# A change to a kernel

A Trainium2 kernel in Tile. Each change is traced through the code before it is run; then its result is given, and at the end why.

## The inputs

From the reference program:

~~~python
D_MODEL = 1024
BATCH = 1
SEQ = 512
DEPTH = 2
HEAD_DIM = 64
MIX_WIDTH = D_MODEL
FOX_HEADS = MIX_WIDTH // (4 * HEAD_DIM)
MOBA_HEADS = MIX_WIDTH // (4 * HEAD_DIM)
RWKV_HEADS = MIX_WIDTH // (2 * HEAD_DIM)
FOX_WIDTH = FOX_HEADS * HEAD_DIM
MOBA_WIDTH = MOBA_HEADS * HEAD_DIM
RWKV_WIDTH = RWKV_HEADS * HEAD_DIM
RWKV_DECAY_LORA = 64
RWKV_ICLR_LORA = 64
RWKV_GATE_LORA = 160
RWKV_GN_EPS = 64e-5
FOX_IN = 3 * FOX_WIDTH + FOX_HEADS
MOBA_IN = 3 * MOBA_WIDTH
RWKV_IN = 3 * RWKV_WIDTH + RWKV_DECAY_LORA + RWKV_ICLR_LORA + RWKV_GATE_LORA
IN_WIDTH = FOX_IN + MOBA_IN + RWKV_IN
FOX_QBLOCK = 128
MOBA_BLOCK = 256
MOBA_TOPK = 3
MOBA_QCHUNK = 32
ROPE_THETA = 500000.0
ROPE_DIM = HEAD_DIM // 4
FFN_DIM = 2816
MEM_LEN = 256
XATTN_HEADS = 4
XATTN_HEAD_DIM = 128
XATTN_WIDTH = XATTN_HEADS * XATTN_HEAD_DIM
NORM_EPS = 1e-6
kernel_name = 'hybrid_fox_rwkv7_moba_macaron'
~~~

The reference program's inputs, by name, type and shape:

~~~text
x: float32 [1, 512, 1024]
mem: float32 [1, 256, 1024]
positions: int32 [1, 512]
ffn1_norm: float32 [2, 1024]
ffn1_w_in: float32 [2, 1024, 5632]
ffn1_w_out: float32 [2, 2816, 1024]
mix_norm: float32 [2, 1024]
mix_w_in: float32 [2, 1024, 3364]
mix_w_out: float32 [2, 1024, 1024]
fox_f_bias: float32 [2, 4]
fox_q_gain: float32 [2, 64]
fox_k_gain: float32 [2, 64]
moba_q_gain: float32 [2, 64]
moba_k_gain: float32 [2, 64]
rwkv_mu: float32 [2, 1824]
rwkv_w0: float32 [2, 512]
rwkv_w2: float32 [2, 64, 512]
rwkv_a0: float32 [2, 512]
rwkv_a2: float32 [2, 64, 512]
rwkv_g2: float32 [2, 160, 512]
rwkv_k_k: float32 [2, 512]
rwkv_k_a: float32 [2, 512]
rwkv_r_k: float32 [2, 8, 64]
rwkv_ln_w: float32 [2, 512]
rwkv_ln_b: float32 [2, 512]
xattn_norm: float32 [2, 1024]
xattn_mem_norm: float32 [2, 1024]
xattn_w_q: float32 [2, 1024, 512]
xattn_w_kv: float32 [2, 1024, 1024]
xattn_q_gain: float32 [2, 128]
xattn_k_gain: float32 [2, 128]
xattn_w_out: float32 [2, 512, 1024]
ffn2_norm: float32 [2, 1024]
ffn2_w_in: float32 [2, 1024, 5632]
ffn2_w_out: float32 [2, 2816, 1024]
~~~

## The kernel

This version passes the check below. Parts that the changes do not touch are left out, as marked.

~~~python
import numpy as np
import concourse.bass as bass
from concourse import mybir
from concourse.masks import make_identity
F32 = mybir.dt.float32
F32R = mybir.dt.float32r
BF16 = mybir.dt.bfloat16
I32 = mybir.dt.int32
AF = mybir.ActivationFunctionType
ALU = mybir.AluOpType
AX = mybir.AxisListType
PSUM = bass.MemoryType.PSUM
P = 128
D = 1024
KC = D // P
# ... lines 16 to 23 stand in the diff
Z_LO = Z_R + 3 * 512
DECAY = float(np.exp(-0.5))
GN_EPS = 64e-5
INV_FREQ = [1.0, 0.1939227432012558, 0.03760603070259094, 0.007292664609849453, 0.0014142135623842478,
            0.00027424818836152554, 5.3182957344688475e-05, 1.0313385246263351e-05]
TWO_PI = 2 * np.pi
MAGIC = 1.5 * 2.0 ** 23
SAFE_PI = float(np.nextafter(np.float32(np.pi), np.float32(0)))
def _pi_parts():
# ... lines 33 to 36 left out
_INS = ['x', 'mem', 'positions', 'ffn1_norm', 'ffn1_w_in', 'ffn1_w_out', 'mix_norm', 'mix_w_in', 'mix_w_out',
        'fox_f_bias', 'fox_q_gain', 'fox_k_gain', 'moba_q_gain', 'moba_k_gain',
# ... lines 39 to 41 left out
H = (slice(0, 64), slice(64, 128))
def c3(ap):
    return ap.rearrange("p (c t) -> p c t", c=8)
def f32(ap):
    return ap.bitcast(F32)
class TagPool:
    def __init__(self, pool, bufs):
        self.pool, self.bufs = pool, bufs
    def tile(self, shape, dtype, name, tag):
        return self.pool.tile(shape, dtype, name=name, tag=tag, bufs=self.bufs.get(tag, 1))
class Trunk:
# ... lines 53 to 67 left out
    def split(self, v, gain=None):
# ... lines 69 to 74 left out
        nc.scalar.activation(hv, v, AF.Copy)
# ... lines 76 to 78 left out
        mm = self.nc.tensor.matmul
        mm(ps, lh, rh, start=start, stop=False)
        mm(ps, lh, rl, start=False, stop=False)
        mm(ps, ll, rh, start=False, stop=stop)
    def setup(self, const):
        nc, ins = self.nc, self.ins
        self.ident = const.tile([P, P], F32, name="ident")
# ... lines 86 to 88 left out
        rows = [('ffn1_norm', 8), ('mix_norm', 8), ('xattn_norm', 8), ('xattn_mem_norm', 8), ('ffn2_norm', 8),
# ... lines 90 to 99 left out
    def load_params(self, pool, pspool):
        nc, ins = self.nc, self.ins
        n = self.nparam
        for l in range(DEPTH):
            st = pool.tile([P, P], F32, name="pstage", tag="pstage")
# ... lines 105 to 120 left out
    def par(self, name, l, i=0):
        o = self.poff[name] + i
        return self.params[:, l, o:o + 1]
# ... lines 124 to 134 left out
        ps = pspool.tile([P, 512], F32, name="psx", tag="st")
# ... lines 136 to 143 left out
    def norm_chunk(self, m, pspool):
# ... lines 145 to 153 left out
        sq = pool.tile([P, S], F32, name="sq", tag="sq")
# ... lines 155 to 158 left out
        ps = pspool.tile([P, 512], F32, name="psx", tag="st")
# ... lines 160 to 173 left out
        self.nc.gpsimd.tensor_tensor(out, in_, self.mhalf.to_broadcast(list(in_.shape)), op=ALU.pow)
    def project_out(self, pspool, chunks, w, coef, after=None):
# ... lines 176 to 179 left out
            ps = pspool.tile([P, 512], F32, name="acc", tag="acc")
# ... lines 181 to 190 left out
        after = None
# ... lines 192 to 199 left out
                        ps = ap.tile([P, 512], F32, name="acc", tag="acc")
# ... lines 201 to 227 left out
        ps = pspool.tile([P, 512], F32, name="psx", tag="st")
# ... lines 229 to 234 left out
    def make_masks(self, const, tmp):
# ... lines 236 to 238 left out
        self.blk = const.tile([P, P], F32, name="blk")
# ... lines 240 to 245 left out
        self.gmask = const.tile([P, 2, 64], F32, name="gmask")
# ... lines 247 to 252 left out
        t1 = tmp.tile([P, 64], F32, name="lmask1", tag="lmask1", bufs=1)
        for h in range(4):
# ... lines 255 to 257 left out
            nc.gpsimd.affine_select(out=t1[r, c], in_=self.ones[r, :32], pattern=[[1, 32]], compare_op=ALU.is_ge,
                                    fill=0.0, base=-16, channel_multiplier=0)
            nc.gpsimd.affine_select(out=self.lmask[r, c], in_=t1[r, c], pattern=[[0, 32]], compare_op=ALU.is_ge,
                                    fill=0.0, base=15, channel_multiplier=-1)
        self.id64 = const.tile([P, 64], F32, name="id64")
# ... lines 263 to 287 left out
        d = self.dpar = const.tile([P, DEPTH, 13], F32, name="dpar")
# ... lines 289 to 295 left out
    def rope_tables(self, const, pool, pspool):
# ... lines 297 to 299 left out
        pf = pool.tile([NT, P], F32, name="posf", tag="posf")
        nc.vector.tensor_copy(pf, pi)
        ps = pspool.tile([P, 512], F32, name="psx", tag="st")
# ... lines 303 to 308 left out
        k = pool.tile([P, NT, 8], F32, name="kk", tag="kr")
        r = pool.tile([P, 2, NT, 8], F32, name="rr", tag="rr")
        nc.vector.tensor_scalar(k, ang, 1.0 / TWO_PI, MAGIC, op0=ALU.mult, op1=ALU.add)
        nc.vector.tensor_scalar(k, k, MAGIC, None, op0=ALU.subtract)
        src = ang
        for c in PI_PARTS:
            nc.vector.scalar_tensor_tensor(r[:, 0], k, -c, src, op0=ALU.mult, op1=ALU.add)
            src = r[:, 0]
        nc.vector.tensor_scalar(r[:, 1], r[:, 0], TWO_PI / 4, None, op0=ALU.add)
        nc.vector.tensor_scalar(k, r[:, 1], TWO_PI / 2, None, op0=ALU.is_gt)
        nc.vector.scalar_tensor_tensor(r[:, 1], k, -TWO_PI, r[:, 1], op0=ALU.mult, op1=ALU.add)
# ... lines 320 to 323 left out
        for i in range(2):
            c = slice(8 * i, 8 * i + 8)
            nc.vector.tensor_copy(self.sc[:, 0, :, c], sc[:, 1])
            nc.vector.tensor_scalar(self.sc[:, 1, :, c], sc[:, 0], 2.0 * i - 1, None, op0=ALU.mult)
    def zproj(self, pspool, wh, wl, m):
        ps = pspool.tile([P, 512], F32, name="acc", tag="acc")
# ... lines 330 to 332 left out
    def shift(self, ps, m, mu, out):
        nc = self.nc
        z = self.rw.tile([P, S + 1], F32, name="zt", tag="zt")
        nc.gpsimd.memset(z[:m, 0:1], 0.0)
        nc.vector.tensor_tensor(z[:m, 1:], ps[:m], self.rsb[:m], op=ALU.mult)
        nc.gpsimd.tensor_tensor(out, z[:m, 0:S], z[:m, 1:], op=ALU.subtract)
        nc.vector.scalar_tensor_tensor(out, out, mu, z[:m, 1:], op0=ALU.mult, op1=ALU.add)
    def rwkv_prep(self, l, ap, rp, at, ab):
        nc, rw = self.nc, self.rw
        w = self.ins['mix_w_in'][l]
        self.tw = rw.tile([P, S], F32, name="tw", tag="tw")
        ps = self.zproj(ap, *self.weights(w[:, Z_LO:Z_LO + P]), P)
        self.shift(ps, P, self.par('rwkv_mu', l, 12), self.tw)
        nc.scalar.activation(self.tw[0:64], self.tw[0:64], AF.Tanh)
        self.gs = []
        for i, m in ((0, P), (1, 32)):
            g = rw.tile([P, S], F32, name=f"gs{i}", tag=f"gs{i}")
            if i == 0:
                ps = self.zproj(ap, *self.weights(w[:, Z_LO + P:Z_LO + 256]), P)
            else:
                ps = self.zproj(ap, *self.weights(w[:, Z_LO + 256:Z_LO + 288], w[:, 768:772]), 36)
                self.fox_gates(l, ps, rp, at, ab)
            self.shift(ps, m, self.par('rwkv_mu', l, 13 + i)[:m], g[:m])
            nc.scalar.activation(g[:m], g[:m], AF.Tanh, scale=0.5)
            nc.vector.tensor_scalar(g[:m], g[:m], 0.5, 0.5, op0=ALU.mult, op1=ALU.add)
            self.gs.append(g)
    def fox_gates(self, l, ps, rp, at, ab):
        nc, rw = self.nc, self.rw
        fb = rw.tile([P, 1], F32, name="fb", tag="fb")
        with nc.allow_non_contiguous_dma(reason="four biases"):
            nc.scalar.dma_start(fb[32:36, :], self.ins['fox_f_bias'][l].unsqueeze(1))
# ... lines 364 to 370 stand in the diff
        nc.vector.tensor_copy(f, pf[:, :16])
        e = rw.tile([P, 16], F32, name="fe", tag="fe")
        nc.vector.scalar_tensor_tensor(e, f, -1.0, f, op0=ALU.mult, op1=ALU.min)
        nc.scalar.activation(e, e, AF.Exp)
        q = rw.tile([P, 16], F32, name="fq", tag="fq")
        nc.vector.tensor_scalar(q, e, 2.0, None, op0=ALU.add)
        nc.vector.reciprocal(q, q)
        nc.vector.tensor_tensor(e, e, q, op=ALU.mult)
        t2 = rw.tile([P, 16], F32, name="ft", tag="ft")
        nc.vector.tensor_tensor(t2, e, e, op=ALU.mult)
        nc.vector.tensor_scalar(q, t2, 1.0 / 15, None, op0=ALU.mult)
        for d in (13, 11, 9, 7, 5, 3):
            nc.vector.scalar_tensor_tensor(q, q, 1.0 / d, t2, op0=ALU.add, op1=ALU.mult)
# ... lines 384 to 390 stand in the diff
                                 start=u == 0, stop=u == t)
        cp = rw.tile([P, 3, 16], BF16, name="cp", tag="cp")
        nc.vector.tensor_copy(f, pc[:, :16])
        for i in range(3):
            nc.vector.tensor_copy(cp[:, i], f)
            if i < 2:
                nc.vector.tensor_tensor(f, f, cp[:, i], op=ALU.subtract)
        src = cp.rearrange("p i (t a h) -> p i t a h", t=NT, a=2)
        for dst, o, sg in ((self.cq, 0, 1.0), (self.ck, 3, -1.0)):
            pd = ab.tile([P, 2, 512], F32, name="sp", tag="sp")
            for a in range(2):
                tb = at.tile([P, NT, P], F32, name="p", tag="p" if a == 0 else "pT")
                nc.gpsimd.memset(tb, 1.0)
                for i in range(3):
                    nc.vector.tensor_scalar(tb.rearrange("p t (h c) -> p t h c", h=2)[:, :, :, o + i], src[:, i, :, a, :], sg, None,
                                            op0=ALU.mult)
                for t in range(NT):
                    nc.tensor.transpose(pd[:, a, t * P:(t + 1) * P], tb[:, t], self.ident)
            nc.vector.tensor_copy(dst, pd)
    def rwkv_z(self, l, hp, ap):
        w, rw = self.ins['mix_w_in'][l], self.rw
        krv = []
        for i, nm in ((1, "k"), (0, "r"), (2, "v")):
            c = Z_R + i * 512 + hp * P
            pz = self.zproj(ap, *self.weights(w[:, c:c + P]), P)
            out = rw.tile([P, S], F32, name="z" + nm, tag="z" + nm)
# ... lines 417 to 430 stand in the diff
        nc.scalar.dma_start(lw[0:64, :], self.ins['rwkv_w2'][l][:, ch])
        nc.scalar.dma_start(lw[64:128, :], self.ins['rwkv_a2'][l][:, ch])
# ... lines 433 to 448 stand in the diff
        Dt = rw.tile([P, 8, 65], F32, name="Dt", tag="Dt")
        nc.gpsimd.memset(Dt[:, :, 0:1], 1.0)
        nc.scalar.activation(Dt[:, :, 1:65], c3(L), AF.Exp)
        Di = rw.tile([P, S], F32, name="Di", tag="Di")
# ... lines 453 to 502 stand in the diff
        A = rw.tile([64, 16, 16], F32, name="A16", tag="A16")
        for q in range(4):
            d = slice(16 * q, 16 * q + 16)
            nc.sync.dma_start(A[d], scA.rearrange("h c s t -> (h c) s t")[:, d, d])
        I = rw.tile([64, 16, 16], F32, name="P16", tag="P16")
        tmp = rw.tile([64, 16, 16], F32, name="T16", tag="V2")
        nc.vector.tensor_copy(I, self.id16[0:64])
        for u in range(15, 0, -1):
            n = 16 - u
            nc.vector.tensor_tensor(tmp[:, 0:u, 0:n], A[:, 0:u, u:u + 1].to_broadcast([64, u, n]),
                                    I[:, u:u + 1, u:16].to_broadcast([64, u, n]), op=ALU.mult)
            nc.vector.tensor_tensor(I[:, 0:u, u:16], I[:, 0:u, u:16], tmp[:, 0:u, 0:n], op=ALU.subtract)
        for q in range(4):
            d = slice(16 * q, 16 * q + 16)
            nc.sync.dma_start(scP.rearrange("h c s t -> (h c) s t")[:, d, d], I[d])
        Pf = st["Pf"] = rw.tile([P, 8, 64], F32, name="Pf", tag="Pf")
# ... lines 519 to 543 stand in the diff
        for h in range(2):
            nc.gpsimd.tensor_tensor(A1[H[h]], G[H[h], h], self.lmask[H[h]].unsqueeze(1).to_broadcast([64, 8, 64]), op=ALU.mult)
        p0 = ps()
        for c in range(8):
            for h in range(2):
# ... lines 549 to 560 stand in the diff
                b0 = slice(64 * h, 64 * h + 32)
                mm(p3[b0, c, 0:32], Pf[b0, c, 0:32], V1[b0, c, 0:32], start=True, stop=True)
        p2 = ps()
        for c in range(8):
            for h in range(2):
                mm(p2[H[h], c, :], V1[H[h], c, :], Pf[H[h], c, :], start=True, stop=True)
        for h in range(2):
# ... lines 568 to 573 stand in the diff
            b0, b1 = slice(64 * h, 64 * h + 32), slice(64 * h + 32, 64 * h + 64)
# ... lines 575 to 651 stand in the diff
        nc.vector.tensor_scalar(var, var, 1.0 / 64, GN_EPS, op0=ALU.mult, op1=ALU.add)
        self.rsqrt(var, var)
        nc.vector.tensor_tensor(yc, yc, var.unsqueeze(2).to_broadcast([P, 8, 64]), op=ALU.mult)
        pyt = ps(1)[:, 0, :]
        for t in range(NT):
# ... lines 657 to 667 stand in the diff
            pss = [ap.tile([P, 512], F32, name="acc", tag="acc") for _ in range(2)]
            for t in range(NT):
                o = pss[t // 2][:, (t % 2) * 256:(t % 2) * 256 + 256]
                for i, (wh, wl) in enumerate(parts):
                    for kk in range(4):
                        k = 4 * i + kk
                        a, b = self.xh[:, k, t * P:(t + 1) * P], self.xl[:, k, t * P:(t + 1) * P]
                        mm = self.nc.tensor.matmul
                        mm(o, a, wh[:, kk, :], start=k == 0, stop=False)
                        mm(o, b, wh[:, kk, :], start=False, stop=False)
                        mm(o, a, wl[:, kk, :], start=False, stop=k == KC - 1)
            for t in range(NT):
                sink(t, pss[t // 2][:, (t % 2) * 256:(t % 2) * 256 + 256], u * 256, (u + 1) * 256)
    def values(self, l, col, ap, vt):
        def sink(t, ps, lo, hi):
            self.nc.scalar.activation(vt[:, t, :], ps, AF.Copy, scale=self.rs[:, t:t + 1])
        self.ztok(self.ins['mix_w_in'][l], col, (2,), ap, sink)
    def heads(self, w, col, u, ap, at, ab, dst, d, gain, pre=None):
        nc = self.nc
        n = NT * 256 // d
        q = at.tile([P, NT, 256], F32, name="p", tag="p")
        def sink(t, ps, lo, hi):
            nc.scalar.activation(q[:, t, :], ps, AF.Copy, scale=self.rs[:, t:t + 1])
        self.ztok(w, col, (u,), ap, sink)
        def finish():
            sq = at.tile([P, NT, 256], F32, name="pT", tag="pT")
            self.head_rms(at, q.rearrange("p t (h d) -> p (t h) d", d=d), sq.rearrange("p t (h d) -> p (t h) d", d=d), n, d)
            if pre is not None:
                pre(q, sq)
            ps = ab.tile([P, 2, 512], F32, name="sp", tag="sp")
            for a in range(2):
                for t in range(NT):
                    nc.tensor.transpose(ps[:, a, t * P:(t + 1) * P], q[:, t, a * P:(a + 1) * P], self.ident)
            if gain is None:
                nc.vector.tensor_copy(dst, ps)
            else:
                nc.scalar.activation(dst, ps, AF.Copy, scale=gain)
        return finish
    def head_rms(self, at, q3, sq3, n, d):
        nc = self.nc
        nc.gpsimd.tensor_tensor(sq3, q3, q3, op=ALU.mult)
        r = at.tile([P, 16], F32, name="hr", tag="hr")
        nc.vector.tensor_reduce(r[:, :n], sq3, axis=AX.X, op=ALU.add)
        nc.vector.tensor_scalar(r[:, :n], r[:, :n], 1.0 / d, EPS, op0=ALU.mult, op1=ALU.add)
        self.rsqrt(r[:, :n], r[:, :n])
        nc.vector.tensor_tensor(q3, q3, r[:, :n].unsqueeze(2).to_broadcast([P, n, d]), op=ALU.mult)
    def rope(self, l, i):
        nc = self.nc
        def pre(q, tmp):
            nc.vector.tensor_tensor(q.rearrange("p t (h d) -> p (t h) d", d=64), q.rearrange("p t (h d) -> p (t h) d", d=64),
                                    self.gm[:, i, :].unsqueeze(1).to_broadcast([P, 16, 64]), op=ALU.mult)
            x = q.rearrange("p t (h d) -> p t h d", d=64)[:, :, :, 0:16]
            m = tmp.rearrange("p t (i h d) -> p i t h d", i=4, d=16)
            c, s = (self.sc[:, j].unsqueeze(2).to_broadcast([P, NT, 4, 16]) for j in range(2))
            nc.vector.tensor_tensor(m[:, 0], x, c, op=ALU.mult)
            nc.vector.tensor_tensor(m[:, 1, :, :, 0:8], x[:, :, :, 8:16], s[:, :, :, 0:8], op=ALU.mult)
            nc.vector.tensor_tensor(m[:, 1, :, :, 8:16], x[:, :, :, 0:8], s[:, :, :, 8:16], op=ALU.mult)
            nc.vector.tensor_tensor(x, m[:, 0], m[:, 1], op=ALU.add)
        return pre
    def softmax_pt(self, at, bp, sp, n, scale=1.0):
# ... lines 728 to 732 left out
        sm = at.tile([P, 2], F32, name="sm", tag="sm")
# ... lines 734 to 737 left out
        pt = bp.tile([P, 2, 512], F32, name="sp", tag="sp")
# ... lines 739 to 747 left out
    def causal(self, at, bp, qT, kT, vt, t, pr, out, fox):
        nc = self.nc
        mm = nc.tensor.matmul
        n = (t + 1) * P
        tq = slice(t * P, n)
        sp = bp.tile([P, 2, 512], F32, name="sp", tag="sp")
        for h in range(2):
            mm(sp[:, h, :n], qT[H[h], pr, tq], kT[H[h], pr, :n], start=True, stop=False)
        if fox:
            for h in range(2):
                r = slice(64 * h, 64 * h + 6)
                mm(sp[:, h, :n], self.cq[r, pr, tq], self.ck[r, pr, :n], start=False, stop=False)
        for h in range(2):
            mm(sp[:, h, tq], self.identb, self.maskb, start=False, stop=True)
        pT = self.softmax_pt(at, bp, sp, n)
        po = bp.tile([P, 2, 512], F32, name="sp", tag="sp")[:, 0] if bp.bufs.get("po") is None else \
            bp.tile([P, 512], F32, name="po", tag="po")
        for h in range(2):
            c = slice((2 * pr + h) * 64, (2 * pr + h + 1) * 64)
            for j in range(t + 1):
                mm(po[H[h], :P], vt[:, j, c], pT[:, h, j, :], start=j == 0, stop=j == t)
        out(po[:, :P])
# ... lines 770 to 773 left out
    def mem_kv(self, l, kv, at, bp):
        nc = self.nc
        self.mkT = kv.tile([P, 4, 256], F32, name="mkT", tag="mkT")
        self.mv = kv.tile([P, 2, 512], F32, name="mv", tag="mv")
# ... lines 778 to 783 left out
        sq = mtk[:, 1, 0]
# ... lines 785 to 788 left out
        for k in range(0, KC, 2):
            ps = bp.tile([P, 512], F32, name="acc", tag="acc")
# ... lines 791 to 793 left out
            for i in range(2):
                g = self.par('xattn_mem_norm', l, k + i)
                src = ps[:, i * 256:(i + 1) * 256]
# ... lines 797 to 800 left out
        for u in range(4):
            ps = bp.tile([P, 512], F32, name="acc", tag="acc")
            parts = [self.weights(w[512 * i:512 * i + 512, u * 256:(u + 1) * 256]) for i in range(2)]
            for t in range(2):
                for i, (wh, wl) in enumerate(parts):
                    for kk in range(4):
                        k = 4 * i + kk
                        self.three(ps[:, t * 256:(t + 1) * 256], mh[:, k, t * P:(t + 1) * P], ml[:, k, t * P:(t + 1) * P],
                                   wh[:, kk, :], wl[:, kk, :], k == 0, k == KC - 1)
            dst = kt if u < 2 else self.mv
            for t in range(2):
                nc.scalar.activation(dst[:, t, (u % 2) * 256:(u % 2) * 256 + 256], ps[:, t * 256:(t + 1) * 256], AF.Copy,
                                     scale=ms[:, t:t + 1])
        for t in range(2):
            self.head_rms(at, kt[:, t, :].rearrange("p (h d) -> p h d", h=4),
                          mtk[:, 1, 1, t * 512:(t + 1) * 512].rearrange("p (h d) -> p h d", h=4), 4, P)
            ps = bp.tile([P, 512], F32, name="acc", tag="acc")
            for h in range(4):
                nc.tensor.transpose(ps[:, h * P:(h + 1) * P], kt[:, t, h * P:(h + 1) * P], self.ident)
            nc.vector.tensor_scalar(self.mkT[:, :, t * P:(t + 1) * P], ps.rearrange("p (h k) -> p h k", h=4),
                                    self.par('xattn_k_gain', l), None, op0=ALU.mult)
    def xattn(self, l, xp, bp):
        nc = self.nc
        mm = nc.tensor.matmul
        oh = xp.tile([P, 4, S], F32R, name="oh", tag="oh")
        ol = xp.tile([P, 4, S], F32R, name="ol", tag="ol")
        qTs, fin = [], []
        for u in range(2):
            qTs.append(xp.tile([P, 2, S], F32, name="xqT", tag="xqT"))
            fin.append(self.heads(self.ins['xattn_w_q'][l], 0, u, bp, xp, bp, qTs[u], P, self.par('xattn_q_gain', l)))
        for u in range(2):
            fin[u]()
            for t in range(NT):
                tq = slice(t * P, (t + 1) * P)
                sp = bp.tile([P, 2, 512], F32, name="sp", tag="sp")
                for i in range(2):
                    mm(sp[:, i, :256], qTs[u][:, i, tq], self.mkT[:, 2 * u + i, :], start=True, stop=True)
                pT = self.softmax_pt(xp, bp, sp, 256, scale=P ** -0.5)
                po = bp.tile([P, 512], F32, name="po", tag="po")
                for i in range(2):
                    h = 2 * u + i
                    for j in range(2):
                        mm(po[:, i * P:(i + 1) * P], self.mv[:, j, h * P:(h + 1) * P], pT[:, i, j, :], start=j == 0, stop=j == 1)
                src = po[:, :256].rearrange("p (h q) -> p h q", h=2)
                o = oh[:, 2 * u:2 * u + 2, tq]
                nc.scalar.activation(o, src, AF.Copy)
                nc.vector.tensor_tensor(ol[:, 2 * u:2 * u + 2, tq], src, f32(o), op=ALU.subtract)
        return oh, ol
    def mixer_and_xattn(self, l):
# ... lines 850 to 854 left out
        xt = self.xp.tile([P, KC, S], F32, name="qkT", tag="x")
        fq, fk, mq, mk = (xt[:, 2 * i:2 * i + 2, :] for i in range(4))
        with sb("raw") as raw:
            fv = raw.tile([P, NT, 256], F32, name="fv", tag="fv")
            mv = raw.tile([P, NT, 256], F32, name="mvv", tag="mvv")
            self.yr = raw.tile([P, 6, S], F32, name="yr", tag="yr")
            self.cq = raw.tile([P, 2, S], BF16, name="cq", tag="cq")
            self.ck = raw.tile([P, 2, S], BF16, name="ck", tag="ck")
            self.gm = raw.tile([P, 2, 64], F32, name="gm", tag="gm")
            for i, nm in enumerate(('moba_q_gain', 'moba_k_gain')):
# ... lines 865 to 916 stand in the diff
                with pp("bp") as bp_:
                    self.yh = yy.tile([P, KC, S], F32R, name="yh", tag="yh")
                    self.yl = yy.tile([P, KC, S], F32R, name="yl", tag="yl")
                    bp = TagPool(bp_, {"acc": 1, "po": 1, "sp": 3})
                    with sb("at") as at_:
                        at = TagPool(at_, {"p": 2, "pT": 2, "mx": 2, "sm": 2, "hr": 2})
                        def step(t, pr):
                            self.causal(at, bp, mq, mk, mv, t, pr,
                                        lambda ps: self.split_y(ps, 6 + pr, slice(t * P, (t + 1) * P)), False)
                        for k in range(6):
                            nc.scalar.activation(self.yh[:, k, :], self.yr[:, k, :], AF.Copy)
                            nc.gpsimd.tensor_tensor(self.yl[:, k, :], self.yr[:, k, :], f32(self.yh[:, k, :]), op=ALU.subtract)
                        for t in range(NT):
                            for pr in range(2):
                                step(t, pr)
                        self.mem_kv(l, kv, at, bp)
                with sb("sq") as sqp, pp("wo", 4) as ap, pp("wos", 2) as sp:
                    self.x = self.xp.tile([P, KC, S], F32, name="x", tag="x")
# ... lines 935 to 937 left out
                    self.project_out(ap, [(k, self.yh[:, k, :], self.yl[:, k, :]) for k in (2, 3, 4, 5, 0, 1, 6, 7)],
                                     self.ins['mix_w_out'][l], 1.0, lambda m: self.norm_chunk(m, sp))
                yy_.__exit__(None, None, None)
                with sb("xa") as xa_:
                    xp = TagPool(xa_, {"p": 3, "pT": 2, "mx": 2, "sm": 2, "hr": 2, "xqT": 2})
                    with pp("xb", 1) as xb_:
                        oh, ol = self.xattn(l, xp, TagPool(xb_, {"acc": 2, "po": 2, "sp": 2}))
                    with sb("sq") as sqp, pp("wo", 4) as ap, pp("wos", 2) as sp:
                        self.norm_begin('ffn2_norm', l, sqp)
                        self.project_out(ap, [(k, oh[:, k, :], ol[:, k, :]) for k in range(4)],
                                         self.ins['xattn_w_out'][l], 1.0, lambda m: self.norm_chunk(m, sp))
    def run(self):
        tc, nc = self.tc, self.nc
        with tc.tile_pool(name="const", bufs=1) as const, tc.tile_pool(name="xg", bufs=1) as self.xg, \
                tc.tile_pool(name="xs", bufs=1) as self.xp, \
                tc.tile_pool(name="small", bufs=1) as self.small, tc.tile_pool(name="w", bufs=1) as wp:
            self.wpool = TagPool(wp, {"wraw": 3, "whi": 3, "wlo": 3})
            self.setup(const)
            self.x = self.xp.tile([P, KC, S], F32, name="x", tag="x")
            self.scx = self.tc.dram_tile([KC, P, S], F32, name="scx")
# ... lines 958 to 993 left out
~~~

## The check

Each version is built for the chip and then run in the instruction-level simulator with its race detector on. The run must end, and the outputs must be finite and agree with the reference within bounds. A version can fail by a data race, a semaphore race, a deadlock, NaN or inf, wrong values, a read of memory that it has not written, or a refusal by the build. The simulator fills memory that was never written with NaN and refuses most reads of bytes that still belong to an earlier tile. Tile gives a tile its slot at its first write; tiles of one tag take their slots in the order in which the code first writes them, while other ready work may be reordered; a deadlock over slots is found when the kernel is built. The race detector takes semaphore waits and drains, with what follows from them, as order. Queue order serves between TensorE's matmuls and transposes, except in the row-tile case below; on another engine it does not order a compute instruction's write after an earlier compute instruction's read, whatever the distance. It also counts as data races, when nothing orders them, two engines on one PSUM bank and 32-partition quadrant, reads included; two matmuls from different row tiles of one tiling mode into one bank and quadrant; and two Pool instructions in which different Q7 cores both read or both write the same 16 partitions, the cores being counted from each operand's start partition. A wait on an engine's compute instruction covers its earlier compute instructions. Most reads of SBUF or PSUM bytes last written under another tensor's name are refused, padding included.

## Change 1, to the kernel above

~~~diff
--- before.py
+++ after.py
@@ -16,8 +16,9 @@
 S = 512
 NT = S // P
 DEPTH = 2
-RW = {"e": 3, "tk1": 2, "tk2": 3, "zv": 2, "Pf": 2, "DC": 2}
-RP = {"acc": 2, "el": 1, "t1": 1, "t2": 2, "sp": 1}
+CHAIN, STEPS = 3000, 1500
+RW = {"e": 3, "tk1": 2, "tk2": 3, "zr": 2, "Pf": 2, "DC": 2, "N": 2}
+RP = {"acc": 2, "t": 4, "sp": 1}
 FF = 2816
 EPS = 1e-6
 Z_R = 772 + 768
@@ -364,7 +365,7 @@
         fz = rw.tile([P, S], F32, name="fz", tag="e")
         nc.vector.tensor_tensor(fz[32:36], ps[32:36], self.rsb[32:36], op=ALU.mult)
         nc.vector.tensor_scalar(fz[32:36], fz[32:36], fb[32:36], None, op0=ALU.add)
-        pf = rp.tile([P, 512], F32, name="t1", tag="t1")
+        pf = self.bank(1)[:, 0]
         for t in range(NT):
             nc.tensor.transpose(pf[:, t * 4:t * 4 + 4], fz[32:36, t * P:(t + 1) * P], self.ident[32:36, 32:36])
         f = rw.tile([P, 16], F32, name="f", tag="f")
@@ -384,7 +385,7 @@
         nc.vector.scalar_tensor_tensor(q, q, 1.0, e, op0=ALU.add, op1=ALU.mult)
         nc.vector.tensor_scalar(f, f, 0.0, None, op0=ALU.min)
         nc.vector.scalar_tensor_tensor(f, q, -2.0, f, op0=ALU.mult, op1=ALU.add)
-        pc = rp.tile([P, 512], F32, name="t1", tag="t1")
+        pc = self.bank(1)[:, 0]
         for t in range(NT):
             for u in range(t + 1):
                 nc.tensor.matmul(pc[:, t * 4:t * 4 + 4], self.upper if u == t else self.ones, f[:, u * 4:u * 4 + 4],
@@ -417,14 +418,13 @@
             self.shift(pz, P, self.par('rwkv_mu', l, 4 * i + hp), out)
             krv.append(out)
         return krv
-    def rwkv_scaled(self, l, hp, krv, rp):
-        nc, rw = self.nc, self.rw
+    def bank(self, c=8):
+        return self.tp.tile([P, 512], F32, name="t", tag="t").rearrange("p (c t) -> p c t", c=c)
+    def rwkv_scaled(self, l, hp, st):
+        nc, rw, ps = self.nc, self.rw, self.bank
         mm, tr = nc.tensor.matmul, nc.tensor.transpose
         ch = slice(hp * P, hp * P + P)
-        k, r, v = krv
-        st = {"v": v}
-        def ps():
-            return rp.tile([P, 512], F32, name="el", tag="el")
+        k, r, v = st["krv"]
         def e():
             return rw.tile([P, S], F32, name="e", tag="e")
         lw = rw.tile([P, P], F32, name="lw", tag="lw")
@@ -433,16 +433,23 @@
         kkg = self.par('rwkv_k_k', l, hp)
         sq = e()
         nc.scalar.activation(sq, k, AF.Square, scale=kkg)
-        pn = ps()
+        pn = ps(1)
         for t in range(NT):
-            mm(pn[:, 2 * t:2 * t + 2], sq[:, t * P:(t + 1) * P], self.blk[:, 63:65], start=True, stop=True)
+            mm(pn[:, 0, 2 * t:2 * t + 2], sq[:, t * P:(t + 1) * P], self.blk[:, 63:65], start=True, stop=True)
         rn = rw.tile([P, 8], F32, name="rn", tag="rn")
-        nc.vector.tensor_scalar(rn, pn[:, :8], 1e-24, None, op0=ALU.max)
+        nc.vector.tensor_scalar(rn, pn[:, 0, :8], 1e-24, None, op0=ALU.max)
         self.rsqrt(rn, rn)
-        pw = ps()
+        yield
+        pw = ps(1)[:, 0]
         mm(pw, lw[0:64, :], self.tw[0:64, :], start=True, stop=True)
         ld = e()
         nc.scalar.activation(ld, pw, AF.Tanh, scale=0.5, bias=self.dpar[:, l, hp:hp + 1])
+        yield
+        pa = ps(1)[:, 0]
+        mm(pa, lw[64:128, :], self.tw[64:128, :], start=True, stop=True)
+        a = rw.tile([P, S], F32, name="a", tag="a")
+        nc.scalar.activation(a, pa, AF.Tanh, scale=0.5, bias=self.dpar[:, l, 4 + hp:5 + hp])
+        yield
         nc.vector.tensor_scalar(ld, ld, -0.5 * DECAY, -0.5 * DECAY, op0=ALU.mult, op1=ALU.add)
         L = e()
         nc.vector.tensor_tensor_scan(L, self.cmask, ld, 0.0, op0=ALU.mult, op1=ALU.add)
@@ -453,50 +460,50 @@
         nc.scalar.activation(Di, L, AF.Exp, scale=-1.0)
         DC = st["DC"] = rw.tile([P, 8, 1], F32, name="DC", tag="DC")
         nc.vector.tensor_copy(DC, Dt[:, :, 64:65])
-        pa = ps()
-        mm(pa, lw[64:128, :], self.tw[64:128, :], start=True, stop=True)
-        a = rw.tile([P, S], F32, name="a", tag="a")
-        nc.scalar.activation(a, pa, AF.Tanh, scale=0.5, bias=self.dpar[:, l, 4 + hp:5 + hp])
         nc.vector.tensor_scalar(a, a, 0.5, 0.5, op0=ALU.mult, op1=ALU.add)
         rx = e().rearrange("p (g d) -> p g d", g=8)
         nc.vector.tensor_copy(rx, rn.unsqueeze(2).to_broadcast([P, 8, 64]))
-        pb = ps()
+        pb = ps(1)[:, 0]
         for t in range(NT):
             tr(pb[:, t * P:(t + 1) * P], rx[:, 2 * t:2 * t + 2, :].rearrange("p a b -> p (a b)"), self.ident)
         kk = e()
         nc.vector.scalar_tensor_tensor(kk, k, kkg, pb, op0=ALU.mult, op1=ALU.mult)
+        yield
         u = e()
         nc.vector.tensor_scalar(u, a, self.par('rwkv_k_a', l, hp), self.dpar[:, l, 8 + hp:9 + hp], op0=ALU.mult, op1=ALU.add)
         nc.gpsimd.tensor_tensor(k, k, u, op=ALU.mult)
         nc.vector.tensor_tensor(a, a, kk, op=ALU.mult)
         b = a
-        E = st["E"] = rw.tile([P, 8, 2, 64], F32, name="E", tag="E")
+        ER = st["ER"] = rw.tile([P, 8, 2, 64], F32, name="ER", tag="ER")
         B = st["B"] = rw.tile([P, 8, 2, 64], F32, name="B", tag="B")
-        for h in range(2):
-            nc.vector.tensor_tensor(E[H[h], :, h, :], c3(kk[H[h]]), Dt[H[h], :, 0:64], op=ALU.mult)
+        nc.vector.tensor_tensor(ER[:, :, 0, :], c3(kk), Dt[:, :, 0:64], op=ALU.mult)
+        for h in range(2):
             nc.vector.tensor_tensor(B[H[h], :, h, :], c3(b[H[h]]), c3(Di[H[h]]), op=ALU.mult)
             nc.vector.tensor_tensor(B[H[h], :, 1 - h, :], c3(k[H[h]]), c3(Di[H[h]]), op=ALU.mult)
-        for h in range(2):
-            nc.scalar.activation(E[H[h], :, 1 - h, :], c3(v[H[h]]), AF.Copy)
-        R = st["R"] = rw.tile([P, 8, 64], F32, name="R", tag="R")
-        nc.vector.tensor_tensor(R, c3(r), Dt[:, :, 1:65], op=ALU.mult)
+        nc.vector.tensor_tensor(ER[:, :, 1, :], c3(r), Dt[:, :, 1:65], op=ALU.mult)
         nc.vector.scalar_tensor_tensor(r, r, self.par('rwkv_r_k', l, hp), k, op0=ALU.mult, op1=ALU.mult)
-        pbn = ps()
+        pbn = ps(1)[:, 0]
         mm(pbn, self.blk, r, start=True, stop=True)
-        nc.vector.tensor_tensor(v, v, pbn, op=ALU.mult)
-        return st
-    def rwkv_inverse(self, l, hp, st, rp):
-        nc, rw = self.nc, self.rw
-        mm, tr = nc.tensor.matmul, nc.tensor.transpose
-        E, B, R, DC = st["E"], st["B"], st["R"], st["DC"]
-        def ps(c=8):
-            return rp.tile([P, 512], F32, name="t1", tag="t1").rearrange("p (c t) -> p c t", c=c)
+        nc.vector.tensor_tensor(r, v, pbn, op=ALU.mult)
+        st["bv"] = r
+        yield
+    def rwkv_gram(self, l, hp, st):
+        nc, rw, ps = self.nc, self.rw, self.bank
+        mm = nc.tensor.matmul
+        ER, B = st["ER"], st["B"]
         G = st["G"] = rw.tile([P, 2, 8, 64], F32, name="G", tag="G")
-        for h in range(2):
-            pg = ps()
-            for c in range(8):
-                mm(pg[:, c, :], B[H[h], c].rearrange("p a b -> p (a b)"), E[H[h], c, h, :], start=True, stop=True)
-            nc.vector.tensor_tensor(G[:, h], pg, self.gmask[:, 0:1, :].to_broadcast([P, 8, 64]), op=ALU.mult)
+        N = st["N"] = rw.tile([P, 2, 8, 64], F32, name="N", tag="N")
+        for q in range(2):
+            pg = [ps(4).rearrange("p c (i t) -> p c i t", i=2) for _ in range(2)]
+            for c in range(4):
+                for h in range(2):
+                    mm(pg[h][:, c].rearrange("p i t -> p (i t)"), B[H[h], 4 * q + c].rearrange("p a b -> p (a b)"),
+                       ER[H[h], 4 * q + c].rearrange("p a b -> p (a b)"), start=True, stop=True)
+            for i, dst in ((0, G), (1, N)):
+                for h in range(2):
+                    nc.vector.tensor_tensor(dst[:, h, 4 * q:4 * q + 4, :], pg[h][:, :, i],
+                                            self.gmask[:, i:i + 1, :].to_broadcast([P, 4, 64]), op=ALU.mult)
+            yield
         scA, scP = self.scA[hp % 2], self.scP[hp % 2]
         for h in range(2):
             nc.sync.dma_start(scA[h].rearrange("c s t -> s c t"), G[H[h], h])
@@ -519,25 +526,44 @@
         for h in range(2):
             nc.sync.dma_start(Pf[H[h]], scP[h].rearrange("c s t -> s c t"))
         yield
-        N = st["N"] = rw.tile([P, 2, 8, 64], F32, name="N", tag="N")
-        for h in range(2):
-            pg = ps()
-            for c in range(8):
-                mm(pg[:, c, :], B[H[h], c].rearrange("p a b -> p (a b)"), R[H[h], c, :], start=True, stop=True)
-            nc.vector.tensor_tensor(N[:, h], pg, self.gmask[:, 1:2, :].to_broadcast([P, 8, 64]), op=ALU.mult)
-        B2 = B.rearrange("p c a b -> p c (a b)")
-        nc.gpsimd.tensor_tensor(B2, B2, DC.to_broadcast([P, 8, P]), op=ALU.mult)
-        BT = st["BT"] = rw.tile([P, 8, P], F32, name="BT", tag="BT")
-        self.rwkv_rows(BT, B, ps)
-        KV = st["KV"] = rw.tile([P, 8, P], F32, name="KV", tag="KV")
-        self.rwkv_rows(KV, E, ps)
+    def rwkv_rows(self, l, hp, st):
+        nc, rw, ps = self.nc, self.rw, self.bank
+        mm, tr = nc.tensor.matmul, nc.tensor.transpose
+        ER, B, G, v = st["ER"], st["B"], st["G"], st["krv"][2]
+        KX = st["KX"] = rw.tile([P, 8, 2, 64], F32, name="KX", tag="KX")
+        KV = st["KV"] = rw.tile([P, 8, 2, 64], F32, name="KV", tag="KV")
+        pk = ps()
+        for c in range(8):
+            for h in range(2):
+                mm(pk[H[h], c, :], ER[H[h], c, 0, :], self.id64[H[h]], start=True, stop=True)
+        nc.scalar.activation(KX[:, :, 0, :], pk, AF.Copy)
+        yield
+        pv = ps()
+        for c in range(8):
+            for h in range(2):
+                mm(pv[H[1 - h], c, :], v[H[h], c * 64:c * 64 + 64], self.id64[H[h]], start=True, stop=True)
+        for h in range(2):
+            nc.scalar.activation(KV[H[1 - h], :, h, :], pv[H[1 - h]], AF.Copy)
+        yield
         px = ps()
         for c in range(8):
             for h in range(2):
-                o = H[1 - h]
-                mm(px[H[h], c, :], G[o, h, c, :], KV[o, c, H[h]], start=True, stop=True)
-        X = st["X"] = rw.tile([P, 8, 64], F32, name="X", tag="X")
-        nc.scalar.activation(X, px, AF.Copy)
+                mm(px[H[h], c, :], G[H[1 - h], h, c, :], KV[H[1 - h], c, h, :], start=True, stop=True)
+        nc.scalar.activation(KX[:, :, 1, :], px, AF.Copy)
+        yield
+        B2 = B.rearrange("p c a b -> p c (a b)")
+        nc.gpsimd.tensor_tensor(B2, B2, st["DC"].to_broadcast([P, 8, P]), op=ALU.mult)
+        BT = st["BT"] = rw.tile([P, 8, P], F32, name="BT", tag="BT")
+        for q in range(2):
+            pk = ps(4)
+            for c in range(4):
+                tr(pk[:, c, :], B2[:, 4 * q + c], self.ident)
+            nc.scalar.activation(BT[:, 4 * q:4 * q + 4], pk, AF.Copy)
+            yield
+    def rwkv_inverse(self, l, hp, st):
+        nc, rw, ps = self.nc, self.rw, self.bank
+        mm = nc.tensor.matmul
+        G, Pf = st["G"], st["Pf"]
         def tk():
             return rw.tile([P, 8, 64], F32, name="tk1", tag="tk1")
         A1 = tk()
@@ -549,12 +575,14 @@
                 mm(p0[H[h], c, :], Pf[H[h], c, :], self.id64[H[h]], start=True, stop=True)
         Tf = tk()
         nc.scalar.activation(Tf, p0, AF.Copy)
+        yield
         p1 = ps()
         for c in range(8):
             for h in range(2):
                 mm(p1[H[h], c, :], A1[H[h], c, :], Tf[H[h], c, :], start=True, stop=True)
         V1 = tk()
         nc.scalar.activation(V1, p1, AF.Copy)
+        yield
         p3 = ps()
         for c in range(8):
             for h in range(2):
@@ -568,6 +596,7 @@
             b0 = slice(64 * h, 64 * h + 32)
             nc.vector.tensor_tensor(Tf[b0, :, 0:32], Tf[b0, :, 0:32], p3[b0, :, 0:32], op=ALU.subtract)
         nc.vector.tensor_tensor(Pf, Pf, p2, op=ALU.subtract)
+        yield
         p4 = ps(16)
         V2 = rw.tile([P, 8, 32], F32, name="V2", tag="V2")
         for h in range(2):
@@ -575,77 +604,81 @@
             for c in range(8):
                 mm(p4[b1, c, :], G[b0, h, c, 32:64], Tf[b0, c, 0:32], start=True, stop=True)
             nc.scalar.activation(V2[b1], p4[b1, 0:8], AF.Copy)
+        yield
         p5 = ps(16)
         for h in range(2):
             b0, b1 = slice(64 * h, 64 * h + 32), slice(64 * h + 32, 64 * h + 64)
             for c in range(8):
                 mm(p5[b0, c, :], V2[b1, c, :], Pf[b1, c, 32:64], start=True, stop=True)
             nc.scalar.activation(Pf[b0, :, 32:64], p5[b0, 0:8], AF.Copy, scale=-1.0)
-    def rwkv_rows(self, dst, src, ps):
+        yield
+    def rwkv_transitions(self, l, hp, st):
+        nc, rw, ps = self.nc, self.rw, self.bank
+        mm = nc.tensor.matmul
+        DC, N, BT, KX, KV, Pf = (st[n] for n in ("DC", "N", "BT", "KX", "KV", "Pf"))
+        def tk():
+            return rw.tile([P, 8, 64], F32, name="tk2", tag="tk2")
+        Ac = st["Ac"] = tk()
+        nc.gpsimd.tensor_tensor(Ac, self.id64.unsqueeze(1).to_broadcast([P, 8, 64]), DC.to_broadcast([P, 8, 64]), op=ALU.mult)
+        W1 = tk()
         for q in range(2):
-            pk = ps(4)
+            pw = ps(4)
+            c4 = slice(4 * q, 4 * q + 4)
             for c in range(4):
-                self.nc.tensor.transpose(pk[:, c, :], src[:, 4 * q + c].rearrange("p a b -> p (a b)"), self.ident)
-            self.nc.scalar.activation(dst[:, 4 * q:4 * q + 4], pk, AF.Copy)
-    def rwkv_states(self, l, hp, st, rp):
-        nc, rw = self.nc, self.rw
+                for h in range(2):
+                    mm(pw[H[h], c, :], Pf[H[h], 4 * q + c, :], KX[H[h], 4 * q + c].rearrange("p a b -> p (a b)"), start=True, stop=True)
+            nc.vector.tensor_copy(W1[:, c4, :], pw[:, :, 0:64])
+            for h in range(2):
+                nc.scalar.activation(KV[H[h], c4, h, :], pw[H[h], :, 64:128], AF.Copy, scale=-1.0)
+            yield
+        pA = ps()
+        for c in range(8):
+            for h in range(2):
+                mm(pA[H[h], c, :], W1[H[h], c, :], BT[H[h], c, H[h]], start=True, stop=True)
+        nc.vector.tensor_tensor(Ac, Ac, pA, op=ALU.subtract)
+        yield
+        pR = ps()
+        for c in range(8):
+            for h in range(2):
+                mm(pR[H[h], c, :], W1[H[h], c, :], N[H[h], h, c, :], start=True, stop=True)
+        Rc = st["Rc"] = tk()
+        nc.vector.tensor_tensor(Rc, st["ER"][:, :, 1, :], pR, op=ALU.subtract)
+        yield
+    def rwkv_states(self, l, hp, st):
+        nc, rw, ps = self.nc, self.rw, self.bank
         mm, tr = nc.tensor.matmul, nc.tensor.transpose
-        R, DC, N, BT, KV, X, Pf, bv = (st[n] for n in ("R", "DC", "N", "BT", "KV", "X", "Pf", "v"))
+        N, BT, KV, Ac, Rc = (st[n] for n in ("N", "BT", "KV", "Ac", "Rc"))
         ch = slice(hp * P, hp * P + P)
+        def tk():
+            return rw.tile([P, 8, 64], F32, name="tk2", tag="tk2")
         g2 = rw.tile([P, 2, P], F32, name="g2", tag="g2")
         nc.sync.dma_start(g2[:, 0, :], self.ins['rwkv_g2'][l][0:P, ch])
         nc.sync.dma_start(g2[0:32, 1, :], self.ins['rwkv_g2'][l][P:160, ch])
-        def ps(c=8):
-            return rp.tile([P, 512], F32, name="t2", tag="t2").rearrange("p (c t) -> p c t", c=c)
-        def tk():
-            return rw.tile([P, 8, 64], F32, name="tk2", tag="tk2")
-        pw1 = ps()
-        for c in range(8):
-            for h in range(2):
-                mm(pw1[H[h], c, :], Pf[H[h], c, :], KV[H[h], c, H[h]], start=True, stop=True)
-        W1 = tk()
-        nc.scalar.activation(W1, pw1, AF.Copy)
-        pw2 = ps()
-        for c in range(8):
-            for h in range(2):
-                mm(pw2[H[h], c, :], Pf[H[h], c, :], X[H[h], c, :], start=True, stop=True)
-        for h in range(2):
-            nc.scalar.activation(KV[H[h], :, H[h]], pw2[H[h]], AF.Copy, scale=-1.0)
-        Ac = tk()
-        nc.gpsimd.tensor_tensor(Ac, self.id64.unsqueeze(1).to_broadcast([P, 8, 64]), DC.to_broadcast([P, 8, 64]), op=ALU.mult)
-        pA = ps()
-        for c in range(8):
-            for h in range(2):
-                mm(pA[H[h], c, :], W1[H[h], c, :], BT[H[h], c, H[h]], start=True, stop=True)
-        nc.vector.tensor_tensor(Ac, Ac, pA, op=ALU.subtract)
-        pR = ps()
-        for c in range(8):
-            for h in range(2):
-                mm(pR[H[h], c, :], W1[H[h], c, :], N[H[h], h, c, :], start=True, stop=True)
-        Rc = tk()
-        nc.vector.tensor_tensor(Rc, R, pR, op=ALU.subtract)
         St = tk()
         pS = ps()
         for c in range(7):
             for h in range(2):
-                mm(pS[H[h], c, :], BT[:, c, H[h]], KV[:, c, H[h]], start=True, stop=c == 0)
+                mm(pS[H[h], c, :], BT[:, c, H[h]], KV[:, c, h, :], start=True, stop=c == 0)
             if c:
                 for h in range(2):
                     mm(pS[H[h], c, :], Ac[H[h], c, :], St[H[h], c, :], start=False, stop=True)
             nc.vector.tensor_copy(St[:, c + 1, :], pS[:, c, :])
         yc, y2 = tk(), tk()
-        sm = rw.tile([P, 2, 2, NT], F32, name="sm", tag="sm")
-        yc5 = yc.rearrange("p (t h) d -> p h t d", h=2)
-        for h in range(2):
-            pY = ps()
-            for c in range(8):
-                o = pY[H[c % 2], c // 2, :]
-                mm(o, N[:, h, c, :], KV[:, c, H[h]], start=True, stop=c == 0)
+        sm = rw.tile([P, 2, NT], F32, name="sm", tag="sm")
+        pYs = [ps(), ps()]
+        for c in range(8):
+            for h in range(2):
+                o = pYs[h][H[c % 2], c // 2, :]
+                mm(o, N[:, h, c, :], KV[:, c, h, :], start=True, stop=c == 0)
                 if c:
                     mm(o, Rc[H[h], c, :], St[H[h], c, :], start=False, stop=True)
-            nc.vector.tensor_reduce(sm[:, 0, h], pY[:, 0:NT], axis=AX.X, op=ALU.add)
-            nc.vector.tensor_scalar(sm[:, 0, h], sm[:, 0, h], 1.0 / 64, None, op0=ALU.mult)
-            nc.vector.tensor_tensor(yc5[:, h], pY[:, 0:NT], sm[:, 0, h].unsqueeze(2).to_broadcast([P, NT, 64]), op=ALU.subtract)
+        for h in range(2):
+            pY = pYs[h][:, 0:NT]
+            nc.vector.tensor_reduce(sm[:, h], pY, axis=AX.X, op=ALU.add)
+            nc.vector.tensor_scalar(sm[:, h], sm[:, h], 1.0 / 64, None, op0=ALU.mult)
+            nc.vector.tensor_tensor(yc.rearrange("p (t h) d -> p h t d", h=2)[:, h], pY,
+                                    sm[:, h].unsqueeze(2).to_broadcast([P, NT, 64]), op=ALU.subtract)
+        yield
         nc.scalar.activation(y2, yc, AF.Square)
         var = rw.tile([P, 8], F32, name="var", tag="var")
         nc.vector.tensor_reduce(var, y2, axis=AX.X, op=ALU.add)
@@ -657,11 +690,13 @@
             tr(pyt[:, t * P:(t + 1) * P], yc[:, 2 * t:2 * t + 2, :].rearrange("p a b -> p (a b)"), self.ident)
         out = self.yr[:, 2 + hp, :]
         nc.scalar.activation(out, pyt, AF.Identity, scale=self.par('rwkv_ln_w', l, hp), bias=self.par('rwkv_ln_b', l, hp))
-        nc.gpsimd.tensor_tensor(out, out, bv, op=ALU.add)
+        nc.gpsimd.tensor_tensor(out, out, st["bv"], op=ALU.add)
+        yield
         pgt = ps(1)[:, 0, :]
         mm(pgt, g2[:, 0, :], self.gs[0], start=True, stop=False)
         mm(pgt, g2[0:32, 1, :], self.gs[1][0:32], start=False, stop=True)
         nc.vector.tensor_tensor(out, out, pgt, op=ALU.mult)
+        yield
     def ztok(self, w, col, us, ap, sink):
         for u in us:
             parts = [self.weights(w[512 * i:512 * i + 512, col + u * 256:col + (u + 1) * 256]) for i in range(2)]
@@ -865,52 +900,54 @@
                 nc.scalar.dma_start(self.gm[:, i, :], self.ins[nm][l].unsqueeze(0).to_broadcast([P, 64]))
             nc.vector.tensor_scalar(self.gm[:, 0, :], self.gm[:, 0, :], 0.125, None, op0=ALU.mult)
             with sb("rw") as rw_, pp("rp", 1) as rp_:
-                rp = TagPool(rp_, RP)
+                rp = self.tp = TagPool(rp_, RP)
                 self.rw = at = TagPool(rw_, RW)
                 w = self.ins['mix_w_in'][l]
-                st, inv = {}, {}
-                def scaled(hp, z=None):
-                    st[hp] = self.rwkv_scaled(l, hp, z or self.rwkv_z(l, hp, rp), rp)
-                    inv[hp] = self.rwkv_inverse(l, hp, st[hp], rp)
-                    next(inv[hp])
-                def rest(hp):
-                    for _ in inv[hp]:
-                        pass
+                sts = [{} for _ in range(4)]
+                def z(hp):
+                    sts[hp]["krv"] = self.rwkv_z(l, hp, rp)
+                def go(*parts):
+                    gens = [f(l, hp, sts[hp]) for f, hp in parts]
+                    with tc.high_priority(offset=CHAIN):
+                        while gens:
+                            gens = [g for g in gens if next(g, gens) is not gens]
                 def fox(t, pr):
-                    self.causal(at, rp, fq, fk, fv, t, pr,
-                                lambda ps: nc.scalar.activation(self.yr[:, pr, t * P:(t + 1) * P], ps, AF.Copy), True)
-                z0 = self.rwkv_z(l, 0, rp)
+                    with tc.high_priority(offset=STEPS):
+                        self.causal(at, rp, fq, fk, fv, t, pr,
+                                    lambda ps: nc.scalar.activation(self.yr[:, pr, t * P:(t + 1) * P], ps, AF.Copy), True)
+                def unit(*a):
+                    f = self.heads(*a)
+                    with tc.high_priority(offset=STEPS):
+                        f()
+                scaled, gram, rows = self.rwkv_scaled, self.rwkv_gram, self.rwkv_rows
+                inverse, trans, states = self.rwkv_inverse, self.rwkv_transitions, self.rwkv_states
+                z(0)
                 self.rwkv_prep(l, rp, rp, at, rp)
-                scaled(0, z0)
-                f0 = self.heads(w, 0, 0, rp, at, rp, fq, 64, self.dpar[:, l, 12:13])
-                rest(0)
-                f0()
-                scaled(1)
-                f0 = self.heads(w, 0, 1, rp, at, rp, fk, 64, self.par('fox_k_gain', l))
-                self.rwkv_states(l, 0, st[0], rp)
-                f0()
-                self.values(l, 0, rp, fv)
-                rest(1)
-                scaled(2)
-                fox(0, 0)
-                self.rwkv_states(l, 1, st[1], rp)
-                fox(0, 1)
-                fox(1, 0)
-                f0 = self.heads(w, 772, 0, rp, at, rp, mq, 64, None, self.rope(l, 0))
-                rest(2)
-                f0()
-                scaled(3)
-                fox(1, 1)
-                fox(2, 0)
-                self.rwkv_states(l, 2, st[2], rp)
-                f0 = self.heads(w, 772, 1, rp, at, rp, mk, 64, None, self.rope(l, 1))
-                rest(3)
-                f0()
-                self.values(l, 772, rp, mv)
-                fox(2, 1)
-                self.rwkv_states(l, 3, st[3], rp)
-                fox(3, 0)
-                fox(3, 1)
+                fill = [[lambda: unit(w, 0, 0, rp, at, rp, fq, 64, self.dpar[:, l, 12:13]),
+                         lambda: unit(w, 0, 1, rp, at, rp, fk, 64, self.par('fox_k_gain', l)),
+                         lambda: self.values(l, 0, rp, fv)],
+                        [lambda: fox(0, 0), lambda: fox(0, 1), lambda: unit(w, 772, 0, rp, at, rp, mq, 64, None, self.rope(l, 0))],
+                        [lambda: fox(1, 0), lambda: fox(1, 1), lambda: fox(2, 0), lambda: unit(w, 772, 1, rp, at, rp, mk, 64, None, self.rope(l, 1))],
+                        [lambda: self.values(l, 772, rp, mv), lambda: fox(2, 1), lambda: fox(3, 0), lambda: fox(3, 1)]]
+                go((scaled, 0))
+                go((gram, 0))
+                for hp in range(4):
+                    n = hp + 1
+                    f = fill[hp]
+                    go((rows, hp))
+                    if n < 4:
+                        z(n)
+                    for g in f[:1]:
+                        g()
+                    go((inverse, hp), *([(scaled, n)] if 0 else []))
+                    for g in f[1:2]:
+                        g()
+                    go((trans, hp), *([(scaled, n)] if n < 4 else []))
+                    for g in f[2:3]:
+                        g()
+                    go((states, hp), *([(gram, n)] if n < 4 else []))
+                    for g in f[3:]:
+                        g()
             with sb("kv") as kv:
                 yy_ = sb("yy")
                 yy = yy_.__enter__()
~~~

### Trace

1. Hunks in order.
- `RW`: `zv` drops to 1 slot, `zr` and `N` get 2. `RP`: tags `el`, `t1`, `t2` merge into `t` with 4 banks.
- `fox_gates`: `pf` and `pc` come from `self.bank(1)[:, 0]`, shape [128, 512].
- `rwkv_scaled`: now a generator; `pa` moves up; `E` and `R` become `ER` [P,8,2,64]; `v * pbn` goes into `r`.
- `rwkv_gram`: `G` and `N` come from one matmul per chunk and head, two banks at a time.
- `rwkv_rows`: new `KX`; `KV` is filled from raw `v`; `B2` scaling and `BT` move here.
- `rwkv_inverse`: yields only.
- `rwkv_transitions`: `Ac`, `W1`, `Rc` (tag `tk2`), one merged `pw`.
- `rwkv_states`: `KV[:, c, h, :]`, two live `pYs`, `sm` [P,2,NT], `st["bv"]`.
- Driver: `go`, `unit`, `fill`, `tc.high_priority`.

2. PSUM space. `acc` 2 + `t` 4 + `sp` 1 × 2 banks = 8 of 8. `self.tp` is set before `rwkv_prep` calls `bank`. Every `t` tile is written and read inside one segment between yields; the largest segment holds `pS` and two `pYs`, 3 of 4 slots.

3. Driver order. `next(g, gens)` gives None at a yield and `gens` at the end, and each of the six functions holds a `yield`. For hp=0: rows0, z(1), fq, inverse0, fk, trans0 with scaled1, fv, states0 with gram1. `fox(0, 0)` comes in hp=1, after fq, fk, fv. All eight (t, pr) pairs appear, with mq in hp=1, mk in `f[3:]` of hp=2, mv in hp=3. For hp=3, n=4 and no partner runs. The binding of `tc` lies in lines 850 to 854, left out, and `high_priority` is not described; neither is judged.

4. Can a one-slot tag wait on a later reader?
- `zv`: v0 is read in scaled0 and by `pv` in rows0; z(1) follows rows0. `zk`: last read in scaled0.
- `zr`: r0 lives to states0, r1 takes slot two, z(2) comes after states0.
- `ER`: rounds of `go((trans,0),(scaled,1))` are q0/`rn`, q1/`pw`, `pA`/`pa`, `pR`/`kk`, end/`ER`. `Rc = ER[:, :, 1, :] - pR` is round 4, the write of ER1 round 5.
- `B`: last read by the transposes in rows0. `G`: last read in inverse0, rewritten in gram1. `KX`, `KV`, `BT`: rewritten in rows1, after states0.
- `N`: N0 is read in states0 while gram1 writes N1, which the second slot covers.
- `V2`: `tmp` in gram and `V2` in inverse alternate.
Each release rests on instructions earlier in the code.

5. `tk2`, 3 slots, first writes now `Ac`, `W1`, `Rc`, `St`, `yc`, `y2`. Does `St` starve? `Ac` and `Rc` are live, since `mm(pS..., Ac[H[h], c, :], St[H[h], c, :])` needs the one and the later `mm(o, Rc[H[h], c, :], St[H[h], c, :], ...)` the other. `W1` is last read by the `pR` matmuls, before `St[:, 1, :]` is written, and slots come from a free pool, so `St` takes that one. `yc` takes that of `Ac` (last read at c=6), `y2` that of `Rc` or `St` after the `pYs` loop. Tag `e`: `sq`, `ld`, `L`, then `rx` after `sq`, `kk` after `ld`, `u` after `L`; three suffice.

6. Row tiles in one bank and quadrant. The Trainium skill, "PSUM — Partial Sum Buffer", states that writes from different row tiles of one tiling mode into one bank and quadrant collide.
- `pg[h]`: rows `H[h]`, 128 output partitions, a separate bank per h.
- `pk` and merged `pw`: rows `H[h]` into partitions `H[h]`; quadrants 0-1 against 2-3.
- `pv`: rows `H[h]` into `H[1 - h]`; `px`: rows `H[1 - h]` into `H[h]`; disjoint quadrants again.
- `pYs[h]`: the only 64-row operands are `Rc[H[h]]`, `St[H[h]]`, one row tile per bank.
A reused `t` bank is released only after its VectorE or ScalarE reader, which itself waited for the matmuls. In `pw`, VectorE reads `[:, :, 0:64]` and ScalarE `[H[h], :, 64:128]` of one bank; Tile serialises two engines on one bank of a tile.

7. Accumulation bits. In `pYs[h]`, c=0 is a single matmul; c=1 has `start=True` at partitions 64-127, column block 0, and its `Rc` matmul follows directly; c=7 does so at block 3. The h=1 group lands in the other bank, so no start falls between a pair. In `pS` the two starts cover different quadrants before the two accumulations.

8. Who writes each new read?
- `ER[:, :, 0, :]` and `ER[:, :, 1, :]` cover all 128 partitions before gram.
- `G`, `N`: q=0 fills chunks 0-3, q=1 chunks 4-7, both h, before the `scA` DMA.
- `KV[H[1 - h], :, h, :]` is written in rows, `KV[H[h], c4, h, :]` in transitions for c4 = 0:4 and 4:8. `px` reads only the first set; `KV[:, c, h, :]` in states reads both.
- `KX[:, :, 0, :]` and `KX[:, :, 1, :]` precede `pw`.
- `St[:, 0]` stays unwritten and `if c:` skips it.
No unwritten byte is touched.

9. Values. The old transpose of `E` gave kk transposed at partitions `H[h]` and v transposed at `H[1 - h]`. Now `ER[H[h], c, 0, :].T @ id64[H[h]]` and `v[H[h], c*64:c*64+64].T @ id64[H[h]]` give the same blocks; `p0` uses `id64[H[h]]` in the same role. `v` is no longer overwritten, so rows sees raw v. `ER[:, :, 1, :]` reads `r` before its two overwrites. `pg[h][:, :, 0]` pairs with `gmask` 0 and `[:, :, 1]` with `gmask` 1, as before. The `DC` scaling of `B2` still follows the `N` matmuls, because rows follows gram. `W1` is columns 0:64 of `pw`, the negated half 64:128. The arithmetic is unchanged.

10. Operands. In the lines that the change adds, GpSimd touches only SBUF (`B2`, `Ac`, `DC`, `id64`, `out`, `bv`), each from partition 0. Each VectorE instruction has at most one PSUM input, and paired SBUF inputs start on the same partition. New matmul outputs are at most 128 fp32 columns; `pw` and `pa` in scaled stay at 512.

11. SBUF space per partition. Removed: `E` 4096, `R` 2048, `X` 2048, second `zv` 2048. Added: `ER` 4096, `KX` 4096, second `N` 4096, second `zr` 2048. Net growth is 14336 − 10240 = 4096 bytes. The printed `rw` tags come to about 87 KiB, `raw` to 24.5 KiB, `x` to 16 KiB. The sizes of `xg`, the weight tiles and `const` are in lines left out, so the total against the roughly 208 KiB that the Trainium skill, "SBUF — State Buffer", gives as usable cannot be formed.

12. Weighing. No fault follows from the printed lines. The open risks are a refusal for space after 4 KiB of growth, and then a slot deadlock on `tk2`. The riskiest new access is the rewrite of the one-slot `ER` by scaled(n) while transitions(hp) reads it; `nc.vector.tensor_tensor(Rc, st["ER"][:, :, 1, :], pR, ...)` stands one round earlier and closes it. The forecast is that the version passes.

Verdict before the run: it passes the check (chance of passing: 72 in 100).

### Result

The version passed the check.

## Why change 1 passed

A near version failed with a data race:

~~~text
PsumBankConflict: PSUM bank conflict (core 0): PE WRITE(t_4041) and the earlier PE WRITE(t_4041) both use PSUM bank 4, partitions 64-95, and nothing orders them: the earlier instruction is PE instruction #2414 and engine PE is only synchronized with PE instructions through #2403. PSUM collision: two Tensor Engine matmuls from different row tiles (stationary operands at SBUF partitions 0 and 64, tiling mode 64x64) write the same PSUM bank quadrant (partitions 64-127 and 64-127) without ordering. The PE array runs different row tiles of one tiling mode concurrently; on trn2 this is NRT error 1004 (PSUM_COLLISION) at 4 or more fp32 columns per matmul and silently wrong sums at 1-2 columns.
[cut]
~~~

From that version to this one:

~~~diff
--- before.py
+++ after.py
@@ -664,17 +664,19 @@
                     mm(pS[H[h], c, :], Ac[H[h], c, :], St[H[h], c, :], start=False, stop=True)
             nc.vector.tensor_copy(St[:, c + 1, :], pS[:, c, :])
-        pY = ps().rearrange("p (h t) d -> p h t d", h=2)
+        yc, y2 = tk(), tk()
+        sm = rw.tile([P, 2, NT], F32, name="sm", tag="sm")
+        pYs = [ps(), ps()]
         for c in range(8):
             for h in range(2):
-                o = pY[H[c % 2], h, c // 2, :]
+                o = pYs[h][H[c % 2], c // 2, :]
                 mm(o, N[:, h, c, :], KV[:, c, h, :], start=True, stop=c == 0)
                 if c:
                     mm(o, Rc[H[h], c, :], St[H[h], c, :], start=False, stop=True)
-        yc, y2 = tk(), tk()
-        sm = rw.tile([P, 2, NT], F32, name="sm", tag="sm")
-        nc.vector.tensor_reduce(sm, pY, axis=AX.X, op=ALU.add)
-        nc.vector.tensor_scalar(sm, sm, 1.0 / 64, None, op0=ALU.mult)
-        nc.vector.tensor_tensor(yc.rearrange("p (t h) d -> p h t d", h=2), pY,
-                                sm.unsqueeze(3).to_broadcast([P, 2, NT, 64]), op=ALU.subtract)
+        for h in range(2):
+            pY = pYs[h][:, 0:NT]
+            nc.vector.tensor_reduce(sm[:, h], pY, axis=AX.X, op=ALU.add)
+            nc.vector.tensor_scalar(sm[:, h], sm[:, h], 1.0 / 64, None, op0=ALU.mult)
+            nc.vector.tensor_tensor(yc.rearrange("p (t h) d -> p h t d", h=2)[:, h], pY,
+                                    sm[:, h].unsqueeze(2).to_broadcast([P, NT, 64]), op=ALU.subtract)
         yield
         nc.scalar.activation(y2, yc, AF.Square)
~~~

The weakest place is the output stage of `rwkv_states`, where the change interleaves the two heads in `for c in range(8): for h in range(2):`. The accumulating `mm(o, Rc[H[h], c, :], St[H[h], c, :], start=False, stop=True)` has its stationary operand at partition 0 for h=0 and at partition 64 for h=1, while the output partitions `H[c % 2]` depend on c alone. Both heads therefore write the same quadrants from different row tiles.

The near version put them in one tile, `pY[H[c % 2], h, c // 2, :]`. Its message matches: one tile `t_4041`, bank 4, stationary operands at partitions 0 and 64, mode 64x64, outputs 64-127 twice. That is an odd c; c=1 is the first trip with `Rc` matmuls, so likely the pair at c=1.

The rule comes from the message and from the Trainium skill, "PSUM — Partial Sum Buffer": TensorE writes from different row tiles of one tiling mode into one bank and quadrant collide, and queue order does not separate them.

`pYs = [ps(), ps()]` with `o = pYs[h][H[c % 2], c // 2, :]` gives each head its own live tile and so its own bank, one 64-row tile per bank. The earlier kernel was protected by `pY = ps()` inside the `h` loop. `pg` in `rwkv_gram` takes two banks for the same reason. No run on a chip is shown.

The trace in hindsight. Step 6 decided it: "one row tile per bank" for `pYs[h]` is the property whose loss failed the near version. Step 10 holds but is not a full list: the matmuls into `pbn` and `pgt`, which are not new, also write 512 columns, still one bank. Step 11 leaves out that `sm` in `rwkv_states` shrinks from 64 to 32 bytes per partition, so the printed shapes give a net growth of 4064 bytes, not 4096. Step 12 named the `ER` rewrite as riskiest; the near run points to `pYs`. The result settles the open doubts: the growth of about 4 KiB fits, and `tk2` builds without a slot deadlock. Step 3 (`tc`) and step 11 (SBUF total) rested on left-out lines.

To carry over. When a change interleaves or merges per-head matmul loops whose stationary operands start at partitions 0 and 64, check for each PSUM tile whether both row tiles write the same output quadrant. If they do, in one bank and one tiling mode and with nothing ordering them, different columns of that bank do not separate them; giving each row tile its own bank does.
